# A change to a kernel

A Trainium2 kernel in Tile for eight cores. Each change is traced through the code before it is run; then its result is given, and at the end why.

## The reference

~~~python
import jax, jax.numpy as jnp
from jax import lax
import numpy as np
D_MODEL = 1024
BATCH = 1
SEQ = 512
DEPTH = 1
CHUNK = 64
Q_BLOCK = 128
GLA_HEADS = 4
GLA_DK = 64
GLA_DV = 128
GLA_LOWRANK = 16
GLA_TAU = 16.0
FOX_HEADS = 8
FOX_HD = 64
D_FF = 2816
CONV_W = 3
EPS = 1e-6
GLA_WIDTH = GLA_HEADS * GLA_DV
FOX_WIDTH = FOX_HEADS * FOX_HD
IN_SPLITS = (GLA_HEADS * GLA_DK, GLA_HEADS * GLA_DK, GLA_WIDTH, GLA_WIDTH, GLA_LOWRANK,
             FOX_WIDTH, FOX_WIDTH, FOX_WIDTH, FOX_HEADS, D_MODEL, D_MODEL)
IN_COLS = sum(IN_SPLITS)
IN_OFFSETS = tuple(int(v) for v in np.cumsum(IN_SPLITS)[:-1])
kernel_name = 'hybrid_gla_fox_convffn_block'
def rmsnorm(x, g):
    xf = x.astype(jnp.float32)
    y = xf * lax.rsqrt(jnp.mean(xf * xf, axis=-1, keepdims=True) + EPS)
    return (y * g.astype(jnp.float32)).astype(x.dtype)
def gla_chunked(q, k, v, log_a):
    B, S, H, dk = q.shape
    dv = v.shape[-1]
    n = S // CHUNK
    def blocks(t):
        return t.astype(jnp.float32).reshape(B, n, CHUNK, H, t.shape[-1]).transpose(0, 3, 1, 2, 4)
    qc, kc, vc, la = blocks(q), blocks(k), blocks(v), blocks(log_a)
    b = jnp.cumsum(la, axis=3)
    q_e = qc * jnp.exp(b)
    k_e = kc * jnp.exp(-b)
    causal = jnp.tril(jnp.ones((CHUNK, CHUNK), dtype=bool))
    scores = jnp.where(causal, jnp.einsum('bhnld,bhnmd->bhnlm', q_e, k_e), 0.0)
    o_intra = jnp.einsum('bhnlm,bhnmv->bhnlv', scores, vc)
    b_last = b[:, :, :, -1:, :]
    chunk_kv = jnp.einsum('bhnld,bhnlv->bhndv', kc * jnp.exp(b_last - b), vc)
    decay = jnp.exp(b_last[:, :, :, 0, :])
    def step(state, inp):
        dec, kv = inp
        return dec[..., None] * state + kv, state
    _, prev = lax.scan(step, jnp.zeros((B, H, dk, dv), jnp.float32),
                       (jnp.moveaxis(decay, 2, 0), jnp.moveaxis(chunk_kv, 2, 0)))
    prev = jnp.moveaxis(prev, 0, 2)
    o = o_intra + jnp.einsum('bhnld,bhndv->bhnlv', q_e, prev)
    return o.transpose(0, 2, 3, 1, 4).reshape(B, S, H, dv).astype(v.dtype)
def fox_attention(q, k, v, log_f):
    B, S, H, d = q.shape
    scale = d ** -0.5
    qh, kh, vh = (t.transpose(0, 2, 1, 3) for t in (q, k, v))
    c = jnp.cumsum(log_f.astype(jnp.float32), axis=1).transpose(0, 2, 1)
    outs = []
    for i in range(S // Q_BLOCK):
        lo, hi = i * Q_BLOCK, (i + 1) * Q_BLOCK
        logits = jnp.einsum('bhqd,bhkd->bhqk', qh[:, :, lo:hi], kh[:, :, :hi]).astype(jnp.float32) * scale
        logits = logits + c[:, :, lo:hi, None] - c[:, :, None, :hi]
        mask = jnp.arange(hi)[None, :] <= jnp.arange(lo, hi)[:, None]
        p = jax.nn.softmax(jnp.where(mask, logits, -jnp.inf), axis=-1)
        outs.append(jnp.einsum('bhqk,bhkd->bhqd', p.astype(v.dtype), vh[:, :, :hi]))
    return jnp.concatenate(outs, axis=2).transpose(0, 2, 1, 3)
def causal_dwconv(u, w, bias):
    S = u.shape[1]
    up = jnp.pad(u, ((0, 0), (CONV_W - 1, 0), (0, 0)))
    out = bias
    for j in range(CONV_W):
        out = out + w[j] * up[:, j:j + S]
    return out
def hybrid_layer(x, norm_mix_g, w_in, gla_alpha_w2, gla_alpha_b, gla_out_norm_g,
                 fox_forget_b, fox_q_norm_g, fox_k_norm_g, gate_b, w_gla_branch,
                 w_fox_branch, w_out, norm_ffn_g, w_up, conv_w, conv_b, w_down):
    B, S, _ = x.shape
    h = rmsnorm(x, norm_mix_g)
    gq, gk, gv, gr, glr, fq, fk, fv, ff, g_gla, g_fox = jnp.split(h @ w_in, IN_OFFSETS, axis=-1)
    log_a = jax.nn.log_sigmoid(glr @ gla_alpha_w2 + gla_alpha_b) / GLA_TAU
    o_gla = gla_chunked(gq.reshape(B, S, GLA_HEADS, GLA_DK) * (GLA_DK ** -0.5),
                        gk.reshape(B, S, GLA_HEADS, GLA_DK),
                        gv.reshape(B, S, GLA_HEADS, GLA_DV),
                        log_a.reshape(B, S, GLA_HEADS, GLA_DK))
    o_gla = rmsnorm(o_gla, gla_out_norm_g.reshape(GLA_HEADS, GLA_DV)).reshape(B, S, GLA_WIDTH) * jax.nn.silu(gr)
    fqh = rmsnorm(fq.reshape(B, S, FOX_HEADS, FOX_HD), fox_q_norm_g)
    fkh = rmsnorm(fk.reshape(B, S, FOX_HEADS, FOX_HD), fox_k_norm_g)
    log_f = jax.nn.log_sigmoid(ff + fox_forget_b)
    o_fox = fox_attention(fqh, fkh, fv.reshape(B, S, FOX_HEADS, FOX_HD), log_f).reshape(B, S, FOX_WIDTH)
    y = jax.nn.sigmoid(g_gla + gate_b[0]) * (o_gla @ w_gla_branch) \
        + jax.nn.sigmoid(g_fox + gate_b[1]) * (o_fox @ w_fox_branch)
    x = x + y @ w_out
    a, val = jnp.split(rmsnorm(x, norm_ffn_g) @ w_up, 2, axis=-1)
    a = causal_dwconv(a, conv_w, conv_b)
    return x + (jax.nn.gelu(a) * val) @ w_down
def setup_float32(seed: int = 0) -> dict:
    key = jax.random.key(0)
    ks = jax.random.split(key, 20)
    L = DEPTH
    nrm = jax.random.normal
    return {
        'x': nrm(ks[0], (BATCH, SEQ, D_MODEL), jnp.float32),
        'norm_mix_g': 1.0 + 0.02 * nrm(ks[1], (L, D_MODEL), jnp.float32),
        'w_in': nrm(ks[2], (L, D_MODEL, IN_COLS), jnp.float32) * D_MODEL ** -0.5,
        'gla_alpha_w2': nrm(ks[3], (L, GLA_LOWRANK, GLA_HEADS * GLA_DK), jnp.float32) * GLA_LOWRANK ** -0.5,
        'gla_alpha_b': 0.1 * nrm(ks[4], (L, GLA_HEADS * GLA_DK), jnp.float32),
        'gla_out_norm_g': 1.0 + 0.02 * nrm(ks[5], (L, GLA_WIDTH), jnp.float32),
        'fox_forget_b': 3.0 + nrm(ks[6], (L, FOX_HEADS), jnp.float32),
        'fox_q_norm_g': 1.0 + 0.02 * nrm(ks[7], (L, FOX_HD), jnp.float32),
        'fox_k_norm_g': 1.0 + 0.02 * nrm(ks[8], (L, FOX_HD), jnp.float32),
        'gate_b': 0.1 * nrm(ks[9], (L, 2, D_MODEL), jnp.float32),
        'w_gla_branch': nrm(ks[10], (L, GLA_WIDTH, D_MODEL), jnp.float32) * GLA_WIDTH ** -0.5,
        'w_fox_branch': nrm(ks[11], (L, FOX_WIDTH, D_MODEL), jnp.float32) * FOX_WIDTH ** -0.5,
        'w_out': nrm(ks[12], (L, D_MODEL, D_MODEL), jnp.float32) * D_MODEL ** -0.5,
        'norm_ffn_g': 1.0 + 0.02 * nrm(ks[13], (L, D_MODEL), jnp.float32),
        'w_up': nrm(ks[14], (L, D_MODEL, 2 * D_FF), jnp.float32) * D_MODEL ** -0.5,
        'conv_w': nrm(ks[15], (L, CONV_W, D_FF), jnp.float32) * CONV_W ** -0.5,
        'conv_b': 0.02 * nrm(ks[16], (L, D_FF), jnp.float32),
        'w_down': nrm(ks[17], (L, D_FF, D_MODEL), jnp.float32) * D_FF ** -0.5,
        'norm_final_g': 1.0 + 0.02 * nrm(ks[18], (D_MODEL,), jnp.float32),
    }
def reference_float32(x, norm_mix_g, w_in, gla_alpha_w2, gla_alpha_b, gla_out_norm_g,
              fox_forget_b, fox_q_norm_g, fox_k_norm_g, gate_b, w_gla_branch,
              w_fox_branch, w_out, norm_ffn_g, w_up, conv_w, conv_b, w_down, norm_final_g):
    for l in range(DEPTH):
        x = hybrid_layer(x, norm_mix_g[l], w_in[l], gla_alpha_w2[l], gla_alpha_b[l], gla_out_norm_g[l],
                         fox_forget_b[l], fox_q_norm_g[l], fox_k_norm_g[l], gate_b[l], w_gla_branch[l],
                         w_fox_branch[l], w_out[l], norm_ffn_g[l], w_up[l], conv_w[l], conv_b[l], w_down[l])
    return rmsnorm(x, norm_final_g)
_drawn_inputs = setup_float32
def setup_float32(seed=0):
    import zlib
    import numpy as np
    out = dict(_drawn_inputs(seed))
    spreads = {}
    factors = {'norm_mix_g': 3.38,
     'gla_alpha_b': 3.805,
     'gla_out_norm_g': 8.0,
     'fox_q_norm_g': 8.0,
     'fox_k_norm_g': 8.0,
     'gate_b': 3.737,
     'norm_ffn_g': 11.284,
     'conv_b': 16.702,
     'norm_final_g': 8.444}
    for name, (base, spread) in spreads.items():
        noise = np.random.default_rng([zlib.crc32(name.encode()), seed]).standard_normal(out[name].shape)
        drawn = base * np.exp(spread * noise) if base else spread * noise
        out[name] = __import__('jax').numpy.asarray(drawn.astype(out[name].dtype))
    for name, factor in factors.items():
        out[name] = (out[name] * factor).astype(out[name].dtype)
    return out
def setup_inputs():
    return {k: jnp.asarray(v).astype(jnp.bfloat16) for k, v in setup_float32(0).items()}
def reference(**inputs):
    out = reference_float32(**{k: v.astype(jnp.float32) for k, v in inputs.items()})
    return jax.tree.map(lambda v: v.astype(jnp.bfloat16), out)
~~~

## The kernel

This version passes the check below. Lines that stand in the diff are not repeated here, as marked.

~~~python
import numpy as np
from concourse import bass, mybir
from concourse.libnrt import CoreAddress, get_dma_mask_from_physical, logical_to_physical_core_id
from concourse.masks import make_identity
FP = mybir.dt.float32
BF = mybir.dt.bfloat16
U8 = mybir.dt.uint8
AF = mybir.ActivationFunctionType
ALU = mybir.AluOpType
ENG = mybir.EngineType
GROUPS = [list(range(8))]
ALL8 = ("core_a", "core_b", "hbm")
PAIRS = ("core_a", "core_b")
EPS = 1e-6
FT = (128, 128, 96)
def input_shard_spec():
    return {
        "x": (None, ALL8, None),
        "gla_alpha_w2": (None, None, PAIRS),
        "gla_alpha_b": (None, PAIRS),
        "gla_out_norm_g": (None, PAIRS),
        "fox_forget_b": (None, ALL8),
        "conv_w": (None, None, ALL8),
        "conv_b": (None, ALL8),
    }
def kernel(tc, ins, outs):
    nc = tc.nc
    out = outs[0]
    act = nc.scalar.activation
    vec = nc.vector
    pool = nc.gpsimd
    mm = nc.tensor.matmul
    ld = nc.sync.dma_start
    la = nc.scalar.dma_start
    with (
        tc.sbuf_pool(name="sb", bufs=1) as sb,
        tc.psum_pool(name="ps", bufs=8) as pp,
        tc.manual_schedule(engines={ENG.PE, ENG.SP, ENG.Pool, ENG.DVE, ENG.Activation}),
    ):
        def T(name, shape, dt=BF):
            return sb.tile(shape, dt, name=name)
        def F32(cols=512, parts=128):
            t = sb.tile([128, 512], FP, name="f32", tag="f32", bufs=11)
            return t[:parts, 0:cols]
        def PS(shape=(128, 512), dt=FP):
            return pp.tile(list(shape), dt, name="bank", tag="bank")
        evx = T("evx", [128, 2, 4, 8, 64])
        evgate = T("evgate", [128, 8, 2, 64])
        evg = T("evg", [128, 8, 64])
        evs = T("evs", [64, 8, 128])
        evf = T("evf", [128, 8, 64])
        evh = T("evh", [128, 2, 8, 4, 64])
        evr = T("evr", [128, 8, 64], FP)
        evu = [T(f"evu{i}", [128, 8, 128]) for i in range(3)]
        fin = T("fin", [128, 8, 514])
        outst = T("outst", [128, 4, 2, 512])
        nc.scalar.preload_act_table_set("natural_log_exp_and_others")
        ident = T("ident", [128, 128])
        make_identity(nc, ident[:])
        xsl = T("xsl", [64, 1024])
        ld(out=xsl[:], in_=ins["x"][0])
        cg = T("cg", [8, 128])
        nc.scalar.dma_start(out=cg[:], in_=ins["norm_mix_g"].rearrange("o (k p) -> (o k) p", p=128))
        w2d = T("w2d", [17, 64])
        la(out=w2d[0:16, :], in_=ins["gla_alpha_w2"][0])
# ... lines 66 to 74 stand in the diff
        wi = ins["w_in"][0].rearrange("(k p) c -> p k c", p=128)
        def wload(dst, off, n):
            return ld(out=dst, in_=wi[:, :, bass.ds(off, n)])
        col = lambda a: a.rearrange("o p -> p o")
        wglr = T("wglr", [128, 8, 16])
        wff = T("wff", [128, 8, 65])
        wgv = T("wgv", [128, 8, 128])
        wgqk = T("wgqk", [128, 8, 128])
        wfqk = T("wfqk", [128, 8, 128])
        wgr = T("wgr", [128, 8, 128])
        wgt = T("wgt", [128, 8, 256])
        c1 = T("c1", [128, 3])
        cgate = T("cgate", [128, 2])
        c2 = T("c2", [12, 128])
        c2a = T("c2a", [8, 128])
        pmask = T("pmask", [128, 3], FP)
        par = np.zeros((2, 128, 3), np.float32)
        par[0, 0:64, 0] = 1.0
        par[1, 64:128, 0] = 1.0
        par[0, :, 1] = 1.0
        par[1, :, 2] = 1.0
        ptab = nc.inline_tensor(par, name="parity")
        ld(out=wglr[:], in_=wi[:, :, 1536:1552])
        wload(wfqk[:, :, 0:64], pid * 64 + 1552, 64)
        wload(wfqk[:, :, 64:128], pid * 64 + 2064, 64)
        ld(out=c1[:, 0:1], in_=ins["fox_forget_b"][0:1, :].to_broadcast([128, 1]))
        ld(out=c1[0:64, 1:2], in_=col(ins["fox_q_norm_g"]))
        ld(out=c1[64:128, 1:2], in_=col(ins["fox_k_norm_g"]))
        ld(out=c1[:, 2:3], in_=col(ins["gla_out_norm_g"]))
        wfb = T("wfb", [128, 4, 1024])
        wgb = T("wgb", [128, 4, 1024])
        wo = T("wo", [128, 8, 1024])
        vec.memset(c2[:], 0.0)
        wu = T("wu", [128, 8, 2, 352])
        def load_rest(first):
            gated(wload(wff[:, :, 1:65], pid * 64 + 2576, 64), first)
            wload(wff[:, :, 0:1], pid + 3088, 1)
            wload(wgqk[:, :, 0:64], hp * 64, 64)
            wload(wgqk[:, :, 64:128], hp * 64 + 256, 64)
            wload(wgv[:], hp * 128 + 512, 128)
            ld(out=pmask[:], in_=ptab[bass.ds(pid % 2, 1), :, :].rearrange("o p f -> (o p) f"))
            wload(wgr[:], hp * 128 + 1024, 128)
            ld(out=cgate[:], in_=ins["gate_b"][0].rearrange("g c -> (g c)")[bass.ds(pid * 256, 256)].rearrange("(i p) -> p i", p=128))
# ... lines 118 to 124 stand in the diff
                ld(out=c2[9 + i:10 + i, :FT[i]], in_=ins["conv_b"][:, i * 128:i * 128 + FT[i]])
        def load_wo(q):
            return ld(out=wo[:, 2 * q:2 * q + 2], in_=ins["w_out"][0].rearrange("(k p) c -> p k c", p=128)[:, 2 * q:2 * q + 2])
        def load_wu(j):
            wuv = ins["w_up"][0].rearrange("(k p) c -> p k c", p=128)
            return ld(out=wu[:, :, j, :], in_=wuv[:, :, bass.ds(pid * 352 + j * 2816, 352)])
        wd = T("wd", [128, 3, 8, 512])
        wdv = ins["w_down"][0].rearrange("(r f) c -> f r c", r=8)
        gz = T("gz", [128, 512])
        def load_gz():
            ld(out=gz[:], in_=ins["norm_final_g"].rearrange("(o c) -> o c", o=1)[:, bass.ds((pid % 2) * 512, 512)].to_broadcast([128, 512]))
        def gated(i, first):
            tc.add_manual_dep(i.ins, first.ins.name, mybir.DependencyInfo(mybir.DependencyClass.Sync, mybir.DependencyReason.DATA), reason="dma turn")
        def load_wd(i, first):
            gated(ld(out=wd[:FT[i], i], in_=wdv[i * 128:i * 128 + FT[i], :, bass.ds((pid % 2) * 512, 512)]), first)
        wrm = T("wrm", [128, 512])
        vec.memset(wrm[:], 1.0)
        pc = T("pc", [128, 4], FP)
        vec.memset(pc[:, 0:1], EPS)
        vec.memset(pc[0:64, 1:2], 1.0)
        vec.memset(pc[64:128, 1:2], -1.0)
        vec.memset(pc[0:64, 2:3], float(np.log(0.125)))
        vec.memset(pc[64:128, 2:3], 0.0)
        epsc = pc[:, 0:1]
        ones = T("ones", [128, 128])
        vec.memset(ones[:], 1.0)
        blk2 = T("blk2", [128, 128])
        vec.memset(blk2[:], 0.0)
        vec.memset(blk2[0:64, 0:64], 1.0)
        vec.memset(blk2[64:128, 64:128], 1.0)
        zer = T("zer", [128, 128])
        vec.memset(zer[:], 0.0)
        scb = T("scb", [128, 2, 128])
        vec.memset(scb[:], 0.0)
        glrT = T("glrT", [17, 256])
        vec.memset(glrT[:], 1.0)
        gmf = T("gmf", [128, 128])
        pool.affine_select(gmf[:], blk2[:], [[1, 128]], ALU.is_ge, 0.0, base=0, channel_multiplier=-1)
        um = T("um", [128, 128])
        pool.affine_select(um[:], ones[:], [[1, 128]], ALU.is_ge, 0.0, base=0, channel_multiplier=-1)
        tri = T("tri", [128, 128])
        pool.affine_select(tri[:], zer[:], [[-1, 128]], ALU.is_ge, 1e30, base=0, channel_multiplier=1)
        ublk = T("ublk", [128, 128], FP)
        vec.tensor_scalar(ublk[:], gmf[:], -1.0 / 16, None, op0=ALU.mult)
        gm = T("gm", [128, 2, 128], U8)
        vec.tensor_copy(gm[:], gmf[:].unsqueeze(1).to_broadcast([128, 2, 128]))
        cgf = T("cgf", [128, 8], FP)
        c2f = T("c2f", [128, 12], FP)
        g2f = T("g2f", [128, 8], FP)
        s3 = lambda a: a.rearrange("p (s t) -> p s t", t=64)
        kb = lambda c: c.unsqueeze(2).to_broadcast([128, c.shape[1], 64])
        shared = [evx[:], evgate[:], evg[:], evs[:], evf[:], evh[:], evr[:], fin[:]] + [e[:] for e in evu]
        with (
            tc.collective(replica_groups=GROUPS, shared_outs=shared, sems=17) as cc,
        ):
            def bcast(i, dst, src, **kw):
                inc = cc.remote_dma_broadcast_einops(dst, src, remote_sem=cc.sems[i], **kw)
                cc.wait_inc(cc.sems[i], inc, acquire=[dst])
            def a2a(i, dst, src):
                bcast(i, dst, src, rearrange="R p S f -> S p R f")
            def ag(i, dst, src):
                bcast(i, dst, src, repeat="R p f -> S p R f")
            def warm(n, cols=512):
# ... lines 188 to 215 stand in the diff
            hk = lambda k: evx[:, k // 4, k % 4].rearrange("p r t -> p (r t)")
            hkt = lambda k, t: hk(k)[:, t * 128:(t + 1) * 128]
            warm(7)
            hx = lambda k: hk(k)[:, bass.ds(half_pe, 256)]
            hxt = lambda k, t: hk(k)[:, bass.ds(half_pe + t * 128, 128)]
            def part(p, w, c0, ks, half=False, n=128):
                for k in ks:
                    mm(p[:], lhsT=w[:, k, c0:c0 + n], rhs=hx(k) if half else hk(k), start=(k == 0), stop=(k == 7))
            def proj(w, c0=0, half=False):
                p = PS([128, 256 if half else 512])
                part(p, w, c0, range(8), half)
                return p
            pg = PS([16, 256])
            pfqk = PS()
            ptf = PS([128, 4, 65])
            def tmf(ks):
                for k in ks:
                    for t in range(4):
                        mm(ptf[:, t, :], lhsT=hkt(k, t), rhs=wff[:, k, :], start=(k == 0 and t == 0), stop=(k == 7), skip_group_check=True)
            part(pg, wglr, 0, range(4), True, 16)
            part(pfqk, wfqk, 0, range(4))
            part(pg, wglr, 0, range(4, 8), True, 16)
            vec.tensor_copy(glrT[0:16, :], pg[:])
            part(pfqk, wfqk, 0, range(4, 6))
            pa = PS([128, 128])
            for t in range(2):
                mm(pa[:, t * 64:(t + 1) * 64], lhsT=glrT[:, t * 128:(t + 1) * 128], rhs=w2d[:], start=True, stop=True)
            part(pfqk, wfqk, 0, range(6, 8))
            ga = F32(128)
            gb = F32(128)
            act(ga, pa[:], AF.Abs)
            vec.tensor_scalar(gb, pa[:], 0.0, None, op0=ALU.min)
            act(ga, ga, AF.Exp, scale=-1.0)
            act(ga, ga, AF.Ln, bias=1.0)
            fsq = T("fsq", [128, 512])
            act(fsq[:], pfqk[:], AF.Square)
            c1f = T("c1f", [128, 3], FP)
            vec.tensor_copy(c1f[:], c1[:])
            vec.tensor_scalar(c1f[0:64, 1:2], c1f[0:64, 1:2], -0.125, None, op0=ALU.mult)
            fb, gqk, gout = c1f[:, 0:1], c1f[:, 1:2], c1f[:, 2:3]
            nla = T("nla", [128, 2, 2, 64], FP)
            dup = lambda a: a.rearrange("p (t d) -> p t d", d=64).unsqueeze(2).to_broadcast([128, 2, 2, 64])
            vec.tensor_tensor(nla[:], dup(ga), dup(gb), op=ALU.subtract)
            xs = T("xs", [128, 8, 64])
            vec.tensor_copy(xs[:], pxs[:])
            tmf(range(6))
            pss = PS()
            mm(pss[:], lhsT=blk2[:], rhs=fsq[:], start=True, stop=True)
            tmf(range(6, 8))
            ffc = T("ffc", [128, 4], FP)
            vec.tensor_scalar(ffc[:], ptf[:, :, 0], fb, None, op0=ALU.add)
            fr = F32()
            act(fr, pss[:], AF.Ln, bias=epsc, scale=1.0 / 64)
            fl = T("fl", [128, 4, 4], FP)
            fh = T("fh", [128, 4])
            flo = T("flo", [128, 4])
            act(fl[:, 0, :], ffc[:], AF.Abs)
            act(fl[:, 1, :], fl[:, 0, :], AF.Exp, scale=-1.0)
            act(fl[:, 2, :], fl[:, 1, :], AF.Ln, bias=1.0)
            act(fr, fr, AF.Exp, scale=-0.5)
            vec.scalar_tensor_tensor(fl[:, 3, :], ffc[:], 0.0, fl[:, 2, :], op0=ALU.min, op1=ALU.subtract)
            vec.tensor_copy(fh[:], fl[:, 3, :])
            vec.tensor_tensor(flo[:], fl[:, 3, :], fh[:], op=ALU.subtract)
            pcu = PS([128, 256])
            for t in range(2):
                mm(pcu[:, t * 128:(t + 1) * 128], lhsT=nla[:, t].rearrange("p e d -> p (e d)"), rhs=ublk[:],
                   start=True, stop=True)
            pgqk = proj(wgqk, half=True)
            ge = F32(256)
            act(ge, pcu[:], AF.Exp, scale=pc[:, 1:2], bias=pc[:, 2:3])
            gd = T("gd", [64, 4], FP)
            act(gd[:], pcu[0:64, :].rearrange("p (n l) -> p n l", l=64)[:, :, 63], AF.Exp)
            pcB = PS()
            pof = PS([128, 4])
            hl = (fh, flo)
            for j in range(4):
                for i, f in enumerate(hl):
                    mm(pcB[:, j * 128:(j + 1) * 128], lhsT=f[:, j:j + 1].to_broadcast([128, 128]), rhs=um[:], start=(i == 0), stop=(i == 1))
            n = 0
            for j in range(3):
                for f in hl:
                    mm(pof[:, j + 1:4], lhsT=ones[:], rhs=f[:, j:j + 1].to_broadcast([128, 3 - j]), start=(n == 0), stop=(n == 5), skip_group_check=True)
                    n += 1
            off = T("off", [128, 4], FP)
            qT = T("qT", [64, 512])
            kT = T("kT", [64, 512])
            vec.scalar_tensor_tensor(kT[:], pfqk[64:128, :], gqk[64:128], fr[64:128, :], op0=ALU.mult, op1=ALU.mult)
            vec.tensor_copy(off[:, 1:4], pof[:, 1:4])
            vec.scalar_tensor_tensor(qT[:], pfqk[0:64, :], gqk[0:64], fr[0:64, :], op0=ALU.mult, op1=ALU.mult)
            cB = F32()
            act(cB[:, 0:128], pcB[:, 0:128], AF.Copy)
            for j in range(1, 4):
                act(cB[:, j * 128:(j + 1) * 128], pcB[:, j * 128:(j + 1) * 128], AF.Identity, bias=off[:, j:j + 1])
            qe = T("qe", [64, 256])
            ke = T("ke", [64, 256])
            vec.tensor_tensor(ke[:], pgqk[64:128, :], ge[64:128, :], op=ALU.mult)
            gP = T("gP", [64, 4], FP)
            qd = T("qd", [64, 3, 64])
            qP = T("qP", [64, 4, 64])
            q3 = qe[:].rearrange("p (n l) -> p n l", l=64)
            ptg = PS([128, 2, 128])
            for k in range(8):
                for t in range(2):
                    mm(ptg[:, t, :], lhsT=hxt(k, t), rhs=wgv[:, k, :], start=(k == 0 and t == 0), stop=(k == 7), skip_group_check=True)
            tmg = T("tmg", [128, 2, 128])
            fv = T("fv", [128, 4, 64])
            vd = T("vd", [128, 4, 2, 64])
            act(fv[:], ptf[:, :, 1:65], AF.Copy)
            act(tmg[:], ptg[:], AF.Copy)
# ... lines 325 to 334 stand in the diff
            pT = [T(f"pT{t}", [128, t + 1, 128]) for t in range(4)]
            dg = [T(f"dg{t}", [128, 128]) for t in range(4)]
            fs = [T(f"fs{t}", [128, 4], FP) for t in range(4)]
            sp = [None] * 4
            def qk(t):
                w = (t + 1) * 128
                sp[t] = PS([128, w])
                mm(sp[t][:], lhsT=qT[:, t * 128:w], rhs=kT[:, 0:w], start=True, stop=False, skip_group_check=True)
                mm(sp[t][:, t * 128:w], lhsT=ident[:], rhs=tri[:], start=False, stop=True, skip_group_check=True)
            def logit(t):
                w = (t + 1) * 128
                vec.tensor_tensor_reduce(lg[t], sp[t][:], cB[:, 0:w], 1.0, 3e38, ALU.add, ALU.min, accum_out=fs[t][:, 0:1])
            def expo(t):
                act(pm[t][:], lg[t], AF.Exp, scale=-1.0, bias=fs[t][:, 0:1], accum_out=fs[t][:, 2:3])
            def diag(t, e=vec):
                vec.reciprocal(fs[t][:, 3:4], fs[t][:, 2:3])
                e.tensor_scalar(dg[t][:], ident[:], fs[t][:, 3:4], None, op0=ALU.mult)
            def ptrans(t, cp=None):
                q = PS([128, t + 1, 128])
                for j in range(t + 1):
                    mm(q[:, j, :], lhsT=pm[t][:, j * 128:(j + 1) * 128], rhs=dg[t][:], start=True, stop=True)
                if cp is None:
                    act(pT[t][:], q[:], AF.Copy)
                else:
                    vec.tensor_copy(pT[t][:], q[:])
            def pv(t):
                w = (t + 1) * 128
                for j in range(t + 1):
                    mm(poT[:, t * 128:w], lhsT=vd[:, j].rearrange("p a d -> p (a d)"), rhs=pT[t][:, j, :], start=(j == 0), stop=(j == t), skip_group_check=True)
            gv = lambda t, lo=0, hi=128: tmg[lo:hi, t, :]
            pool.tensor_copy(vd[:], fv[:].unsqueeze(2).to_broadcast([128, 4, 2, 64]))
            pool.tensor_copy(gP[:, 0:1], pmask[0:64, 2:3])
            for n in range(3):
                pool.tensor_tensor(gP[:, n + 1:n + 2], gP[:, n:n + 1], gd[:, n:n + 1], op=ALU.mult)
            sendg = T("sendg", [128, 2, 256])
            pool.memset(sendg[:], 0.0)
            qk(3)
            logit(3)
            expo(3)
            pkd = PS([128, 2, 64], BF)
            for t in range(2):
                nc.tensor.transpose(pkd[:, t, :], ke[:, t * 128:(t + 1) * 128], ident[0:64, 0:64])
            ket = T("ket", [128, 2, 64])
            vec.tensor_copy(ket[:], pkd[:])
            qk(2)
            logit(2)
            expo(2)
            qk(1)
            pkv = [PS([64, 2, 128]), PS([64, 2, 128])]
# ... lines 384 to 472 stand in the diff
            vec.tensor_tensor(of[:], evf[:, 0::2, :], evf[:, 1::2, :], op=ALU.add)
            og = T("og", [128, 4, 64])
            og_op = vec.tensor_tensor(og[:], evg[:, 0::2, :], evg[:, 1::2, :], op=ALU.add)
            pg2 = PS([128, 8], BF)
            nc.tensor.transpose(pg2[:], c2a[:], ident[0:8, 0:8])
            vec.tensor_copy(g2f[:], pg2[:])
            psf = PS([128, 8, 64])
            for m in range(8):
                for j in range(4):
                    mm(psf[:, m, :], lhsT=wfb[:, j, m * 128:(m + 1) * 128], rhs=of[:, j, :], start=(j == 0), stop=(j == 3))
            y = T("y", [128, 8, 64])
            v3 = lambda a: a.rearrange("p (k t) -> p k t", t=64)
            yf = v3(F32())
            yg = v3(F32())
            vec.tensor_tensor(yf, psf[:], sfx, op=ALU.mult)
            warm(3)
            psg = [PS([128, 4, 64]), PS([128, 4, 64])]
            for h in range(2):
                for m in range(4):
                    for j in range(4):
                        mm(psg[h][:, m, :], lhsT=wgb[:, j, (4 * h + m) * 128:(4 * h + m + 1) * 128], rhs=og[:, j, :], start=(j == 0), stop=(j == 3))
                hs_ = slice(4 * h, 4 * h + 4)
                vec.tensor_tensor(yg[:, hs_], psg[h][:], sgl[:, hs_], op=ALU.mult)
                vec.tensor_tensor(y[:, hs_], yf[:, hs_], yg[:, hs_], op=ALU.add)
            warm(4)
            px = [PS([128, 4, 64]), PS([128, 4, 64])]
            order = [(k, m) for k in range(4) for m in range(8)] + [(k, m) for h in range(2) for k in range(4, 8) for m in range(4 * h, 4 * h + 4)]
            for k, m in order:
                mm(px[m // 4][:, m % 4, :], lhsT=wo[:, k, m * 128:(m + 1) * 128], rhs=y[:, k, :],
                   start=(k == 0 and m % 4 == 0), stop=(k == 7), skip_group_check=True)
            xq = T("xq", [128, 8, 64])
            xb = T("xb", [128, 8, 64])
# ... lines 505 to 515 stand in the diff
            act(xr[:], pxq[:], AF.Ln, bias=epsc, scale=1.0 / 1024)
            last_exp = act(xr[:], xr[:], AF.Exp, scale=-0.5)
# ... lines 518 to 530 stand in the diff
                p = PS([F, 8, 64])
                for k in range(8):
                    mm(p[:], lhsT=wu[:, k, j, i * 128:i * 128 + F], rhs=evh[:, k // 4, :, k % 4, :], start=(k == 0), stop=(k == 7))
                return p[:].rearrange("p r t -> p (r t)")
            cs = [F32(512, F) for F in FT]
            ars = [F32(512, F) for F in FT]
            w = lambda i, j: c2f[:FT[i], 3 * i + j:1 + 3 * i + j]
            def scale(i, a):
                F = FT[i]
                vec.tensor_tensor(ars[i], a, rall[:F], op=ALU.mult)
                act(cs[i], ars[i], AF.Identity, scale=w(i, 2), bias=c2f[:F, 9 + i:10 + i])
            def conv(i):
                c, ar = cs[i], ars[i]
                vec.scalar_tensor_tensor(c[:, 1:], ar[:, 0:511], w(i, 1), c[:, 1:], op0=ALU.mult, op1=ALU.add)
                vec.scalar_tensor_tensor(c[:, 2:], ar[:, 0:510], w(i, 0), c[:, 2:], op0=ALU.mult, op1=ALU.add)
                act(c, c, AF.Gelu_apprx_tanh)
                pool.tensor_tensor(c, c, rall[:FT[i]], op=ALU.mult)
            def emit(i, v):
                F = FT[i]
                u = T(f"u{i}", [F, 4, 2, 128])
                q = lambda a: a.rearrange("p (a t) -> p a t", a=4)
                op = vec.tensor_tensor(u[:, :, 0, :], q(cs[i]), q(v), op=ALU.mult)
                vec.tensor_copy(u[:, :, 1, :], u[:, :, 0, :])
                a2a(6 + i, evu[i][:F], u[:].rearrange("p a b t -> p (a b) t"))
# ... lines 555 to 564 stand in the diff
            scale(1, a1)
            scale(2, a2)
            conv(1)
            conv(2)
            for i in range(3):
                emit(i, up(i, 1))
            nc.scalar.preload_act_table_set("natural_log_exp_and_others")
            pd = PS()
            for i in range(3):
                for r in range(8):
                    F = FT[i]
                    mm(pd[:], lhsT=evu[i][:F, r, :], rhs=wd[:F, i, r, :], start=(i == 0 and r == 0), stop=(i == 2 and r == 7), skip_group_check=True)
                if i == 0:
                    for k in range(4):
                        mm(pd[:, k * 128:(k + 1) * 128], lhsT=resT[:, k].rearrange("p a t -> p (a t)"), rhs=ident[:],
# ... lines 580 to 588 stand in the diff
            for arm in tc.SwitchCoreId([ENG.Pool, ENG.SP, ENG.Activation, ENG.DVE], n=128):
                rank = arm.logical % 8
                if rank:
                    dst = CoreAddress.from_physical(phys(arm, 0))
                    cc.remote_dma(fin[:, rank, :], fin[:, 0, :], remote_sem=cc.sems[13 + rank // 2], pid=dst.pnc, routing_id=dst.rid,
                                  dma_engine_mask=get_dma_mask_from_physical(arm.pa.phys, phys(arm, 0)))
                else:
# ... lines 596 to 602 stand in the diff
                        ld(out=view[g], in_=outst[:, g].rearrange("p h f -> p (h f)"))
~~~

## The check

Each version is built for the chip and then run in the instruction-level simulator with its race detector on. The run must end, and the outputs must be finite and agree with the reference within bounds. A version can fail by a data race, a semaphore race, a deadlock, NaN or inf, wrong values, a read of memory that it has not written, or a refusal by the build. The simulator fills memory that was never written with NaN and refuses most reads of bytes that still belong to an earlier tile. Tile gives a tile its slot at its first write; tiles of one tag take their slots in the order in which the code first writes them, while other ready work may be reordered; a deadlock over slots is found when the kernel is built.

## Change 1, to the kernel above

~~~diff
--- before.py
+++ after.py
@@ -66,9 +66,6 @@
         la(out=w2d[16:17, :], in_=ins["gla_alpha_b"][0:1, :])
         pid = nc.sync.partition_id()
         ppe = nc.tensor.partition_id()
-        pdv = nc.vector.partition_id()
-        half_dve = (pdv % 2) * 256
-        res_dve = (pdv % 2) * 2048 + (pdv // 2) * 512
         half_pe = (ppe % 2) * 256
         even_pe = (ppe // 2) * 256
         hp = pid // 2
@@ -118,7 +115,9 @@
             wload(wgt[:], pid * 256 + 3096, 256)
             ld(out=c2a[:], in_=ins["norm_ffn_g"].rearrange("o (k p) -> (o k) p", p=128))
             ld(out=wfb[:], in_=ins["w_fox_branch"][0].rearrange("(k p) c -> p k c", p=128))
-            ld(out=wgb[:], in_=ins["w_gla_branch"][0].rearrange("(k p) c -> p k c", p=128))
+            load_wgb(0)
+        def load_wgb(h):
+            return ld(out=wgb[:, 2 * h:2 * h + 2], in_=ins["w_gla_branch"][0].rearrange("(k p) c -> p k c", p=128)[:, 2 * h:2 * h + 2])
         def load_c2():
             for i in range(3):
                 ld(out=c2[3 * i:3 + 3 * i, :FT[i]], in_=ins["conv_w"][0, :, i * 128:i * 128 + FT[i]])
@@ -188,28 +187,33 @@
                 p = PS()
                 for _ in range(n):
                     mm(p[:, 0:cols], lhsT=wrm[:, 0:128], rhs=wrm[:, 0:cols], start=True, stop=True)
-            warm(4)
+            warm(2)
             pcg = PS([128, 8], BF)
             nc.tensor.transpose(pcg[:], cg[:], ident[0:8, 0:8])
             vec.tensor_copy(cgf[:], pcg[:])
-            warm(2)
+            warm(3)
             st = T("st", [64, 4], FP)
-            junk = T("junk", [64, 1024])
-            act(junk[:], xsl[:], AF.Square, accum_out=st[:, 0:1])
-            act(st[:, 1:2], st[:, 0:1], AF.Ln, bias=pc[0:64, 0:1], scale=1.0 / 1024)
-            act(st[:, 2:3], st[:, 1:2], AF.Exp, scale=-0.5)
-            hn = T("hn", [64, 1024])
+            junk = T("junk", [64, 2, 512])
+            act(junk[:, 0], xsl[:, 0:512], AF.Square, accum_out=st[:, 0:1])
+            vec.tensor_tensor_reduce(junk[:, 1], xsl[:, 512:1024], xsl[:, 512:1024], 1.0 / 1024, 0.0, ALU.mult, ALU.add, accum_out=st[:, 1:2])
+            vec.tensor_scalar(st[:, 1:2], st[:, 1:2], 1.0, EPS, op0=ALU.mult, op1=ALU.add)
+            act(st[:, 2:3], st[:, 0:1], AF.Ln, bias=st[:, 1:2], scale=1.0 / 1024)
+            act(st[:, 3:4], st[:, 2:3], AF.Exp, scale=-0.5)
+            dgx = T("dgx", [64, 2, 64])
+            vec.tensor_scalar(dgx[:, 0], ident[0:64, 0:64], st[:, 3:4], None, op0=ALU.mult)
+            vec.scalar_tensor_tensor(dgx[:, 1], ident[0:64, 0:64], st[:, 3:4], dgx[:, 0], op0=ALU.mult, op1=ALU.subtract)
             hs = T("hs", [128, 2, 4, 64])
             for h in range(2):
-                hc = slice(h * 512, (h + 1) * 512)
-                vec.tensor_scalar(hn[:, hc], xsl[:, hc], st[:, 2:3], None, op0=ALU.mult)
-            for h in range(2):
-                pt = PS([128, 4, 64], BF)
+                pt = PS([128, 4, 64])
                 for k in range(4):
-                    nc.tensor.transpose(pt[:, k, :], hn[:, h * 512 + k * 128:h * 512 + (k + 1) * 128], ident[0:64, 0:64])
+                    for i in range(2):
+                        mm(pt[:, k, :], lhsT=xsl[:, h * 512 + k * 128:h * 512 + (k + 1) * 128], rhs=dgx[:, i], start=(i == 0), stop=(i == 1))
                 hs_op = vec.tensor_tensor(hs[:, h], pt[:], kb(cgf[:, 4 * h:4 * h + 4]), op=ALU.mult)
                 bcast(h, evx[:, h], hs[:, h], repeat="R p k t -> S p k R t")
             load_rest(hs_op)
+            pdv = nc.vector.partition_id()
+            half_dve = (pdv % 2) * 256
+            res_dve = (pdv % 2) * 2048 + (pdv // 2) * 512
             pxs = PS([128, 8, 64], BF)
             for k in range(8):
                 nc.tensor.transpose(pxs[:, k, :], xsl[:, k * 128:(k + 1) * 128], ident[0:64, 0:64])
@@ -325,10 +329,12 @@
             gbf = T("gbf", [128, 2], FP)
             sendgt = T("sendgt", [128, 8, 2, 64])
             gate_op = [None]
-            def gate(i, p):
+            def gate_a(i, p):
                 e = F32()
                 act(e, p[:], AF.Exp, scale=-1.0, bias=gbf[:, i:i + 1])
                 act(e, e, AF.Ln, bias=1.0)
+                return e
+            def gate_b(i, e):
                 gate_op[0] = act(sendgt[:, :, i, :], s3(e), AF.Exp, scale=-1.0)
             lg = [F32((t + 1) * 128) for t in range(4)]
             pm = [T(f"pm{t}", [128, (t + 1) * 128]) for t in range(4)]
@@ -384,89 +390,87 @@
             for n in range(4):
                 b = (n % 2) * 64
                 mm(pkv[n % 2][:, n // 2, :], lhsT=ket[b:b + 64, n // 2, :], rhs=gv(n // 2, b, b + 64), start=True, stop=True)
+            qk(0)
             R = F32(512, 64).rearrange("p (n d) -> p n d", n=4)
             Rb = T("Rb", [64, 3, 128])
             sfin = T("sfin", [64, 128])
             vec.tensor_copy(R[:, 0, :], pkv[0][:, 0, :])
             logit(1)
+            expo(1)
             pgr = proj(wgr, half=True)
             diag(3)
             ptrans(3)
-            expo(1)
+            logit(0)
+            expo(0)
             def rstep(n):
                 vec.scalar_tensor_tensor(R[:, n + 1, :], R[:, n, :], gd[:, n:n + 1], pkv[(n + 1) % 2][:, (n + 1) // 2, :], op0=ALU.mult, op1=ALU.add)
             rstep(0)
+            pgt0 = PS()
+            part(pgt0, wgt, 0, range(2))
+            diag(2)
+            ptrans(2)
             rstep(1)
             rstep(2)
             sfin_op = vec.tensor_scalar(sfin[:], R[:, 3, :], gd[:, 3:4], None, op0=ALU.mult)
-            diag(2, pool)
             ag(10, evs[:], sfin[:])
-            gated(load_wo(0), sfin_op)
-            qk(0)
-            logit(0)
-            expo(0)
-            ptrans(2)
+            gated(load_wgb(1), sfin_op)
+            load_wo(0)
             vec.tensor_tensor(qe[:], pgqk[0:64, :], ge[0:64, :], op=ALU.mult)
-            diag(1, pool)
-            diag(0, pool)
+            diag(1)
+            poT = PS()
+            pv(3)
+            ptrans(1)
+            diag(0)
             pool.tensor_tensor(qd[:], q3[:, 1:4], gd[:, 0:3].unsqueeze(2).to_broadcast([64, 3, 64]), op=ALU.mult)
             pool.tensor_copy(Rb[:], R[:, 0:3, :])
             pool.tensor_tensor(qP[:], q3, gP[:].unsqueeze(2).to_broadcast([64, 4, 64]), op=ALU.mult)
-            pgt0 = PS()
-            part(pgt0, wgt, 0, range(2))
             psc = PS([128, 2, 128])
             for t in range(2):
                 mm(psc[:, t, :], lhsT=ke[:, t * 128:(t + 1) * 128], rhs=qe[:, t * 128:(t + 1) * 128], start=True, stop=True)
+            ptrans(0)
             vec.copy_predicated(scb[:], gm[:], psc[:])
-            poT = PS()
-            pv(3)
-            ptrans(1)
             part(pgt0, wgt, 0, range(2, 3))
-            ptrans(0)
             pv(2)
-            pog = PS([128, 256])
-            for t in range(2):
-                mm(pog[:, t * 128:(t + 1) * 128], lhsT=gv(t), rhs=scb[:, t, :], start=(t == 0), stop=False, skip_group_check=True)
             pv(1)
             pv(0)
             sendf = T("sendf", [128, 512])
             sendf_op = vec.tensor_scalar(sendf[:], poT[:], pmask[:, 0:1], None, op0=ALU.mult)
             a2a(2, evf[:], s3(sendf[:]))
             gated(load_wo(1), sendf_op)
+            load_wo(2)
+            part(pgt0, wgt, 0, range(3, 8))
+            vec.tensor_scalar(gbf[:], cgate[:], -1.0, None, op0=ALU.mult)
+            pog = PS([128, 256])
+            for t in range(2):
+                mm(pog[:, t * 128:(t + 1) * 128], lhsT=gv(t), rhs=scb[:, t, :], start=(t == 0), stop=False, skip_group_check=True)
             for n in range(1, 4):
                 mm(pog[:, n * 64:(n + 1) * 64], lhsT=Rb[:, n - 1, :], rhs=qd[:, n - 1, :], start=False, stop=False, skip_group_check=True)
-            vec.tensor_scalar(gbf[:], cgate[:], -1.0, None, op0=ALU.mult)
             sl = F32(256)
             act(sl, pgr[:], AF.Exp, scale=-1.0)
             act(sl, sl, AF.Ln, bias=1.0)
             act(sl, sl, AF.Exp, scale=-1.0)
             vec.scalar_tensor_tensor(sl, pgr[:], gout, sl, op0=ALU.mult, op1=ALU.mult)
-            part(pgt0, wgt, 0, range(3, 5))
+            ge0 = gate_a(0, pgt0)
             mm(pog[:], lhsT=evs[:].rearrange("p r d -> p (r d)")[:, bass.ds(even_pe, 128)], rhs=qP[:].rearrange("p n l -> p (n l)"),
                start=False, stop=True, skip_group_check=True)
             gsq = T("gsq", [128, 256])
             act(gsq[:], pog[:], AF.Square)
             vec.tensor_tensor(sl, pog[:], sl, op=ALU.mult)
-            part(pgt0, wgt, 0, range(5, 7))
+            pgt1 = PS()
+            part(pgt1, wgt, 128, range(1))
             pgs = PS([128, 256])
             mm(pgs[:], lhsT=ones[:], rhs=gsq[:], start=True, stop=True)
-            part(pgt0, wgt, 0, range(7, 8))
-            pgt1 = PS()
-            part(pgt1, wgt, 128, range(8))
+            part(pgt1, wgt, 128, range(1, 8))
             grs = F32(256)
             act(grs, pgs[:], AF.Ln, bias=epsc, scale=1.0 / 128)
             act(grs, grs, AF.Exp, scale=-0.5)
             sendg_op = vec.tensor_tensor(sendg[:].rearrange("p a t -> p (a t)")[:, bass.ds(half_dve, 256)], sl, grs, op=ALU.mult)
             a2a(4, evg[:], sendg[:].rearrange("p a (s t) -> p (a s) t", t=64))
-            gated(load_wo(2), sendg_op)
-            load_wo(3)
-            gate(0, pgt0)
-            gate(1, pgt1)
+            gated(load_wo(3), sendg_op)
+            gate_b(0, ge0)
+            gate_b(1, gate_a(1, pgt1))
             a2a(3, evgate[:].rearrange("p r i t -> p r (i t)"), sendgt[:].rearrange("p s i t -> p s (i t)"))
             gated(load_wu(0), gate_op[0])
-            load_wu(1)
-            load_c2()
-            load_gz()
             sgl = evgate[:, 0:4].rearrange("p r i t -> p (r i) t")
             sfx = evgate[:, 4:8].rearrange("p r i t -> p (r i) t")
             of = T("of", [128, 4, 64])
@@ -505,11 +509,14 @@
             pxq = PS([128, 64])
             for h in range(2):
                 hs_ = slice(4 * h, 4 * h + 4)
-                vec.tensor_tensor(xb[:, hs_], px[h][:], xs[:, hs_], op=ALU.add)
+                xb_op = vec.tensor_tensor(xb[:, hs_], px[h][:], xs[:, hs_], op=ALU.add)
                 ag(5 + 6 * h, evh[:, h].rearrange("p r k t -> p r (k t)"), xb[:, hs_].rearrange("p k t -> p (k t)"))
                 act(xq[:, hs_], xb[:, hs_], AF.Square)
                 for k in range(4 * h, 4 * h + 4):
                     mm(pxq[:], lhsT=ones[:], rhs=xq[:, k, :], start=(k == 0), stop=(k == 7))
+            gated(load_wu(1), xb_op)
+            load_c2()
+            load_gz()
             for k in range(8):
                 vec.tensor_scalar(wu[:, k, 0, :], wu[:, k, 0, :], g2f[:, k:k + 1], None, op0=ALU.mult)
             xr = T("xr", [128, 64], FP)
@@ -518,13 +525,11 @@
             ag(12, evr[:], xr[:])
             load_wd(0, last_exp)
             load_wd(1, last_exp)
-            for k in range(8):
-                pool.tensor_scalar(wu[:, k, 1, :], wu[:, k, 1, :], g2f[:, k:k + 1], None, op0=ALU.mult)
+            def vscale(ks):
+                for k in ks:
+                    vec.tensor_scalar(wu[:, k, 1, :], wu[:, k, 1, :], g2f[:, k:k + 1], None, op0=ALU.mult)
             rall = evr[:].rearrange("p r t -> p (r t)")
             nc.scalar.preload_act_table_set("gelu_apprx_tanh_and_others")
-            pc2 = PS([128, 12], BF)
-            nc.tensor.transpose(pc2[:], c2[:], ident[0:12, 0:12])
-            vec.tensor_copy(c2f[:], pc2[:])
             warm(10)
             def up(i, j):
                 F = FT[i]
@@ -555,10 +560,15 @@
                 if i == 0:
                     load_wd(2, op)
             a0 = up(0, 0)
+            pc2 = PS([128, 12], BF)
+            nc.tensor.transpose(pc2[:], c2[:], ident[0:12, 0:12])
+            vec.tensor_copy(c2f[:], pc2[:])
             a1 = up(1, 0)
             a2 = up(2, 0)
             scale(0, a0)
+            vscale(range(3))
             conv(0)
+            vscale(range(3, 8))
             resT = T("resT", [128, 4, 2, 64])
             vec.tensor_copy(resT[:].rearrange("p k a t -> p a k t"),
                             evh[:].rearrange("p h r k t -> p (h r k t)")[:, bass.ds(res_dve, 512)].rearrange("p (a k t) -> p a k t", a=2, k=4))
@@ -580,9 +590,10 @@
                            start=False, stop=False, skip_group_check=True)
             ssv = lambda r: fin[:, r, 512:514].bitcast(FP)
             zj = T("zj", [128, 512])
-            act(zj[:], pd[:], AF.Square, accum_out=ssv(0))
+            zr = T("zr", [128, 9], FP)
+            act(zj[:], pd[:], AF.Square, accum_out=zr[:, 8:9])
             vec.tensor_tensor(fin[:, 0, 0:512], pd[:], gz[:], op=ALU.mult)
-            zr = T("zr", [128, 8], FP)
+            vec.tensor_copy(ssv(0), zr[:, 8:9])
             view = out[0].rearrange("(g p) f -> g p f", p=128)
             phys = lambda arm, r: logical_to_physical_core_id(arm.logical - arm.logical % 8 + r, arm.node_id_4)
             turns = ((1,), (2, 3), (4, 5), (6, 7))
@@ -596,7 +607,7 @@
                     for g, ranks in enumerate(turns):
                         inc = sum(bin(get_dma_mask_from_physical(phys(arm, r), arm.pa.phys)).count("1") for r in ranks)
                         cc.wait_inc(cc.sems[13 + g], inc, acquire=[fin[:, r, :] for r in ranks])
-                        vec.tensor_tensor(zr[:, g:g + 1], ssv(2 * g), ssv(2 * g + 1), op=ALU.add)
+                        pool.tensor_tensor(zr[:, g:g + 1], ssv(2 * g), ssv(2 * g + 1), op=ALU.add)
                         act(zr[:, g:g + 1], zr[:, g:g + 1], AF.Ln, bias=epsc, scale=1.0 / 1024)
                         act(zr[:, 4 + g:5 + g], zr[:, g:g + 1], AF.Exp, scale=-0.5)
                         vec.tensor_scalar(outst[:, g], fin[:, 2 * g:2 * g + 2, 0:512], zr[:, 4 + g:5 + g], None, op0=ALU.mult)
~~~

### Trace

1. The hunks in order:
   - `pdv`, `half_dve` and `res_dve` leave the head.
   - `wgb` is loaded in two halves.
   - Warm-up counts change. The input norm splits its sum over ACT and DVE (`st` columns 0 to 3), `hn` goes, `dgx` is new, and `pt` becomes fp32 matmuls. `pdv` is read after `load_rest`.
   - `gate` splits into `gate_a` and `gate_b`.
   - The middle reorders `qk(0)`, `diag`, `ptrans`, `pgt0`, `pog`, `pgt1` and the `wo`/`wu` loads (tags `bank` and `f32`).
   - `load_wu(1)`, `load_c2` and `load_gz` follow `xb_op`.
   - `vscale` moves from Pool to DVE, and `pc2` moves after `up(0, 0)`.
   - The final sum of squares goes through `zr[:, 8:9]`, and one add per group moves to Pool.

2. Moved registers. The first printed reader of `half_dve` is `sendg_op`, and of `res_dve` is `resT`. Both stand after `pdv = nc.vector.partition_id()` on the same engine, so both names are defined before use.

3. `load_wgb` is called inside `load_rest` but defined after it. Does the name exist? `load_rest(hs_op)` runs much later, after the `def`, so the closure finds it. h=0 covers k rows 0:2 and h=1 covers 2:4, which is all four. The first reader, `psg`, comes after both loads. `load_wo` is called with 0, 1, 2 and 3, and `load_wu` with 0 and 1, each once.

4. The norm. ACT writes the raw sum of columns 0:512 into `st[:, 0:1]`. DVE's `tensor_tensor_reduce` takes scale 1/1024, initial value 0.0, then multiply and add, in the argument order that `logit` uses, so `st[:, 1:2]` holds sum/1024. Then EPS is added. `Ln` has scale 1/1024 on column 0 and bias column 1, giving ln(mean + EPS); the `Exp` at -0.5 goes to column 3. The ScalarE page of the Trainium skill gives func(scale * in + bias), with a per-partition bias allowed. The accumulator output is fp32. The values agree.

5. `dgx`. Half 0 is the bf16 rounding of r times identity, and half 1 is ident*r minus half 0, the residue. For k=0, lhsT is `xsl[:, 0:128]` ([64,128]) and rhs is [64,64], so the output is [128,64] at columns 0:64 of `pt`; k=3 fills columns 192:256. The tile is 1 KiB, inside one bank. Does the `start` of k=1 spoil k=0? The PSUM page says `first_mm` clears bits and not data, and k=0 has already had both its matmuls. The sum stands. `hs` multiplies one PSUM input by `kb(cgf)` from SBUF, which is legal.

6. PSUM slots, eight banks. First writes run: warm 1, pcg 2, warm 3, pt 4 and 5, pxs 6, warm 7, pg 8, pfqk 9, pa 10, ptf 11, pss 12, pcu 13, pgqk 14, pcB 15, pof 16, ptg 17, sp3 18, pkd 19, sp2 20, sp1 21, pkv 22 and 23, sp0 24, pgr 25, q3 26, pgt0 27, q2 28, poT 29, q1 30, psc 31, q0 32, pog 33, pgt1 34, pgs 35. The strictest reading makes tile n wait for tile n-8.
   - q3 waits for sp3, freed by `logit(3)`.
   - pgt0 waits for pkd, freed by the `ket` copy; q2 waits for sp2, freed by `logit(2)`.
   - poT waits for sp1, read by `logit(1)`, which precedes `diag(3)` on DVE.
   - q1 waits for pkv0, last read by `rstep(1)`; psc waits for pkv1, last read by `rstep(2)`. Both precede `sfin`.
   - q0 waits for sp0, read by `logit(0)`.
   - pgs waits for pgt0, read by the first `act` of `gate_a`, which ACT issues before `gsq`.

7. The doubtful one is pog, number 33, which needs pgr released. Does the release depend on pog? `pgr` is read by ACT's `Exp` into `sl` and by `vec.scalar_tensor_tensor(sl, pgr...)`. On DVE that multiply stands behind `sendf` (poT) and `gbf`, and before `sl*pog`. On ACT the three `sl` activations stand before `Square` of pog. PE finishes poT and `part(pgt0, ..., range(3, 8))` before pog. No edge returns to pog. In a free-pool reading the unfreed tiles at q2 are pgqk, pkv0, pkv1, pgr and pgt0 plus q3, also under eight.

8. Cross-engine order. `ptrans(3)` copies on ACT after `expo(1)`, and `expo(0)` follows. `diag(3)` needs only `expo(3)`. `logit(0)` needs `qk(0)`, issued on PE before `pgr`. `diag(2)` follows `rstep(0)` on DVE, and `ptrans(2)` follows on PE. `qe` precedes `psc`; `scb` is written before the moved `pog` matmuls read it. Tile makes these waits.

9. `f32` tag, eleven slots: ga, gb, fr, ge, cB, lg3, lg2, R, lg1, lg0, sl fill them. The twelfth is now `ge0`, taking ga's slot, freed by `nla`; grs takes gb's; the second gate takes fr's, freed by `kT`/`qT`. All three have been released long before. `gbf` is written before `gate_a(0, pgt0)` reads it, and each `gate_b` fills its own `sendgt[:, :, i, :]`.

10. Later loads. SP holds `load_wu(1)` until `xb_op`, which needs `wo`, `wgb` and `wfb`, all queued before it. `load_c2` then fills `c2` before the PE transpose, which now follows `up(0, 0)`; `c2f` is copied on DVE before `scale(0, a0)`. `vscale(range(3))` and `vscale(range(3, 8))` cover k 0 to 7 before `up(0, 1)` reads `wu[:, :, 1]`. The later banks pc2, a1 and a2 keep the same count. No cycle appears.

11. The tail. ACT accumulates into `zr[:, 8:9]` and DVE copies it to `ssv(0)`, bytes 1024:1028 of slot 0, 4-byte aligned, before the `remote_dma` of `fin[:, 0, :]`. `zr` has nine columns; the arms use 0:8. Pool adds two fp32 SBUF columns, legal there, and Pool is in the switch's engine list. Is Pool ordered after the remote arrivals? The `wait_inc` line names `acquire=[fin[:, r, :]...]`, covering ranks 1 to 7 in four turns. Rank 0 is a local DVE write that Tile tracks. ACT's `Ln` then waits on Pool. How `wait_inc` picks its engine is not printed; the acquire is by buffer, not by reader.

12. Weighing: no fault follows from the printed lines. The riskiest new access is Pool's read of `ssv(2 * g)` and `ssv(2 * g + 1)`, closed by the `cc.wait_inc(..., acquire=...)` just above it. Next comes pog's bank, closed by the `sl` multiply that reads `pgr` without needing pog. The forecast is that the version passes.

Verdict before the run: it passes the check (chance of passing: 82 in 100).

### Result

The version produced NaN or inf.

~~~text
concourse.bass_interp.WorkerFailure: Worker process crashed during simulation: 2 (exit code 1), 3 (exit code 1)
Worker 2 raised bass_rust.NonfiniteError: fin_112 has 1 nan elements, 0.0015199416342412452%
(The other workers' errors are in this exception's `raised`, and on stderr.)
~~~

## Trying a fix

Worker 2 reports one NaN in `fin_112`; worker 3's error is not shown. One element at 0.00151994 per cent makes 65792 elements, which is 128 * 514: one rank's slice of `fin` read as bf16, the view that `remote_dma` sends. A NaN inside `pd` would spoil a whole row, so the likely element is in columns 512:514. There `vec.tensor_copy(ssv(0), zr[:, 8:9])` stores an fp32 sum whose low 16 bits are free, and 256 of 65536 patterns have an all-ones bf16 exponent. The former accumulator write had the same exposure; the changed norm arithmetic likely moved the low bits. A repair that keeps the transfer's bf16 view has to store two finite bf16 numbers. High part and residue, as `fh` and `flo` do, give that without changing the transfer's view or the full-row acquire. The readers in the arm must add both parts.

~~~diff
--- before.py
+++ after.py
@@ -589,10 +589,11 @@
                         mm(pd[:, k * 128:(k + 1) * 128], lhsT=resT[:, k].rearrange("p a t -> p (a t)"), rhs=ident[:],
                            start=False, stop=False, skip_group_check=True)
-            ssv = lambda r: fin[:, r, 512:514].bitcast(FP)
+            ssv = lambda r: fin[:, r, 512:514]
             zj = T("zj", [128, 512])
-            zr = T("zr", [128, 9], FP)
+            zr = T("zr", [128, 17], FP)
             act(zj[:], pd[:], AF.Square, accum_out=zr[:, 8:9])
             vec.tensor_tensor(fin[:, 0, 0:512], pd[:], gz[:], op=ALU.mult)
-            vec.tensor_copy(ssv(0), zr[:, 8:9])
+            vec.tensor_copy(fin[:, 0, 512:513], zr[:, 8:9])
+            vec.tensor_tensor(fin[:, 0, 513:514], zr[:, 8:9], fin[:, 0, 512:513], op=ALU.subtract)
             view = out[0].rearrange("(g p) f -> g p f", p=128)
             phys = lambda arm, r: logical_to_physical_core_id(arm.logical - arm.logical % 8 + r, arm.node_id_4)
@@ -608,5 +609,6 @@
                         inc = sum(bin(get_dma_mask_from_physical(phys(arm, r), arm.pa.phys)).count("1") for r in ranks)
                         cc.wait_inc(cc.sems[13 + g], inc, acquire=[fin[:, r, :] for r in ranks])
-                        pool.tensor_tensor(zr[:, g:g + 1], ssv(2 * g), ssv(2 * g + 1), op=ALU.add)
+                        pool.tensor_tensor(zr[:, 9 + 2 * g:11 + 2 * g], ssv(2 * g), ssv(2 * g + 1), op=ALU.add)
+                        pool.tensor_tensor(zr[:, g:g + 1], zr[:, 9 + 2 * g:10 + 2 * g], zr[:, 10 + 2 * g:11 + 2 * g], op=ALU.add)
                         act(zr[:, g:g + 1], zr[:, g:g + 1], AF.Ln, bias=epsc, scale=1.0 / 1024)
                         act(zr[:, 4 + g:5 + g], zr[:, g:g + 1], AF.Exp, scale=-0.5)
~~~

Every element sent from `fin` is then an ordinary bf16 number, so a finite sum can no longer carry a NaN pattern. Two parts keep about 16 significant bits, ample for the final norm. `zr` grows to 17 columns, 68 bytes, while the change removed `hn`. The extra Pool add works on the same partitions and Tile orders it. What remains is a genuine NaN in `pd`, or a later fault that this stop hid. Chance of passing: 85 in 100.

The patched version passed the check.

The run bears out that columns 512:514 carried the NaN and shows that two finite parts end the report; it was not run on a chip. The patch only quiets the check: the fp32 sum was finite, and the copy would have carried its bytes unchanged. The patch adds no cross-engine order; it gives up low bits of the sum (about 16 significant bits remain) and costs one DVE subtract on each core and a second Pool add per group. The cause's "would spoil a whole row" is too narrow: a NaN from `wd` would spoil a column, still more than one element.

## Why change 1 failed

The rule that decides the case is inferred from the element count in the message: the simulator judges bytes by the dtype of the view that is read, here the one that `remote_dma` sends. `fin` is bf16 and the `remote_dma` operand has no bitcast, so an fp32 payload is read as two bf16 numbers. The half with sign and exponent is finite. Of the 65,536 patterns of the other half, 254 are NaNs and 2 are infinities. That makes about 0.5 NaNs expected over 128 partitions, and 3.5 over seven senders.

No printed line protected these bytes before the change: `accum_out=ssv(0)` stored the same packing. The earlier pass likely had sums without such a pattern, a chance of about 3 in 100 by this count. The bits themselves were not printed.

On a chip the copy moves bytes without a cast and the receiver reads them back as fp32, so only the checker objects.

The trace in hindsight. Step 11 is the one that went wrong. It quoted `ssv(0)`, found "bytes 1024:1028 of slot 0, 4-byte aligned", and stopped at alignment and ordering. It assumed that an fp32 payload inside a bf16 tile is harmless as long as the receiver bitcasts it back. The printed lines gave reason to doubt that: `fin = T("fin", [128, 8, 514])` takes the default BF, and the `remote_dma` operand is the whole slot with no bitcast. The 1-in-258 count could have been made there.

The same step left open how `wait_inc` picks an engine. By default it holds none; the buffers in `acquire=` make Pool's reads wait, so its ordering conclusion stands.

Step 12's "no fault follows from the printed lines" is false for the same reason, and so is its forecast. It ranked Pool's read as the riskiest access, but it is not what the message reports: workers 2 and 3 do not run the rank-0 arm. The patched version keeps that read on Pool and passed.

The tile numbers of step 6 and the count of step 9 hold on recount, but step 6's rule that tile n waits for tile n-8 does not. By that rule tile 22, `pkv[0]`, would wait for tile 14, `pgqk`, which `qe` reads on DVE only after the `rstep` calls that need `pkv`. That would be a cycle, yet the version built and ran, as did the kernel before it, which has the same order there. Step 6 left this pair out; the free-pool reading of step 7 is the one that holds.

To carry over. When an fp32 value is bitcast into a bf16 tile that is then sent under the bf16 dtype, count how often its low half reads as NaN. Any upstream change of rounding redraws those bits, so an earlier pass does not cover it.
